# Reordered block-Strassen GEMM schedule, with one weight-block addition moved to an accumulating DMA and the full split depth used at every call

A Trainium2 kernel in Tile, reviewed for correctness before it was run.

## The reference

~~~python
import math
import jax, jax.numpy as jnp
from jax import lax
import numpy as np
D_MODEL = 2048
BATCH = 1
SEQ = 256
DEPTH = 1
N_MEM = 256
MIX_W = D_MODEL // 2
GLA_HEADS = 4
GLA_DV = MIX_W // GLA_HEADS
GLA_DK = GLA_DV // 2
GLA_RANK = 16
GLA_TAU = 16.0
GLA_CHUNK = 64
SB_HEADS = 8
SB_DH = MIX_W // SB_HEADS
SB_BLOCK = 128
MEM_HEADS = 4
MEM_DH = MIX_W // MEM_HEADS
N_BRANCH = 3
D_FF = int(math.ceil(8 * D_MODEL / 3 / 256) * 256)
EPS = 1e-6
SPLIT_SIZES = [
    GLA_HEADS * GLA_DK,
    GLA_HEADS * GLA_DK,
    GLA_HEADS * GLA_DV,
    GLA_HEADS * GLA_DV,
    GLA_RANK,
    SB_HEADS * SB_DH,
    SB_HEADS * SB_DH,
    SB_HEADS * SB_DH,
    MEM_HEADS * MEM_DH,
    N_BRANCH * D_MODEL,
]
IN_W = int(sum(SPLIT_SIZES))
SPLIT_POINTS = [int(p) for p in np.cumsum(SPLIT_SIZES)[:-1]]
kernel_name = "hybrid_gla_stickbreaking_memxattn_gated"
def rmsnorm(x, g):
    xf = x.astype(jnp.float32)
    y = xf * lax.rsqrt(jnp.mean(xf * xf, axis=-1, keepdims=True) + EPS)
    return (y * g.astype(jnp.float32)).astype(x.dtype)
def gla_mixer(q, k, v, log_a):
    B, T, H, dk = q.shape
    dv = v.shape[-1]
    N = T // GLA_CHUNK
    def chunk(a):
        return a.astype(jnp.float32).reshape(B, N, GLA_CHUNK, H, a.shape[-1]).transpose(0, 3, 1, 2, 4)
    qc = chunk(q) * (dk ** -0.5)
    kc, vc, gc = chunk(k), chunk(v), chunk(log_a)
    b = jnp.cumsum(gc, axis=3)
    b_last = b[:, :, :, -1:, :]
    q_e = qc * jnp.exp(b)
    k_e = kc * jnp.exp(-b)
    k_d = kc * jnp.exp(b_last - b)
    decay = jnp.exp(b_last[:, :, :, 0, :])
    causal = jnp.tril(jnp.ones((GLA_CHUNK, GLA_CHUNK), dtype=bool))
    s = jnp.where(causal, jnp.einsum('bhncd,bhnsd->bhncs', q_e, k_e), 0.0)
    o_intra = jnp.einsum('bhncs,bhnsv->bhncv', s, vc)
    def step(S, inp):
        qe, kd, vv, dec = inp
        o = jnp.einsum('bhcd,bhdv->bhcv', qe, S)
        S = S * dec[..., :, None] + jnp.einsum('bhcd,bhcv->bhdv', kd, vv)
        return S, o
    xs = (jnp.moveaxis(q_e, 2, 0), jnp.moveaxis(k_d, 2, 0), jnp.moveaxis(vc, 2, 0), jnp.moveaxis(decay, 2, 0))
    S0 = jnp.zeros((B, H, dk, dv), jnp.float32)
    _, o_inter = lax.scan(step, S0, xs)
    o = o_intra + jnp.moveaxis(o_inter, 0, 2)
    return o.transpose(0, 2, 3, 1, 4).reshape(B, T, H, dv)
def stick_breaking_mixer(q, k, v):
    B, T, H, d = q.shape
    NB = T // SB_BLOCK
    scale = d ** -0.5
    qt = q.transpose(0, 2, 1, 3)
    kt = k.transpose(0, 2, 1, 3)
    vt = v.transpose(0, 2, 1, 3)
    idx = jnp.arange(SB_BLOCK)
    later = (idx[:, None] > idx[None, :]).astype(jnp.float32)
    outs = []
    for i in range(NB):
        L = (i + 1) * SB_BLOCK
        qi = qt[:, :, i * SB_BLOCK:L]
        kb = kt[:, :, :L]
        vb = vt[:, :, :L]
        z = jnp.einsum('bhqd,bhkd->bhqk', qi, kb).astype(jnp.float32) * scale
        mask = jnp.arange(L)[None, :] < (i * SB_BLOCK + idx)[:, None]
        l = jnp.where(mask, jax.nn.log_sigmoid(-z), 0.0).reshape(B, H, SB_BLOCK, i + 1, SB_BLOCK)
        within = jnp.einsum('bhqnj,js->bhqns', l, later)
        tot = jnp.sum(l, axis=-1)
        after = lax.cumsum(tot, axis=3, reverse=True) - tot
        rest = (within + after[..., None]).reshape(B, H, SB_BLOCK, L)
        A = jnp.where(mask, jnp.exp(jax.nn.log_sigmoid(z) + rest), 0.0)
        outs.append(jnp.einsum('bhqk,bhkd->bhqd', A.astype(vb.dtype), vb))
    out = jnp.concatenate(outs, axis=2)
    return out.transpose(0, 2, 1, 3).reshape(B, T, H * d)
def memory_mixer(q, mem_k, mem_v):
    B, T, H, d = q.shape
    s = jnp.einsum('bthd,bmhd->bhtm', q, mem_k).astype(jnp.float32) * (d ** -0.5)
    p = jax.nn.softmax(s, axis=-1)
    o = jnp.einsum('bhtm,bmhd->bthd', p.astype(mem_v.dtype), mem_v)
    return o.reshape(B, T, H * d)
def setup_inputs(seed: int = 0) -> dict:
    key = jax.random.key(seed)
    ks = jax.random.split(key, 24)
    L, D = DEPTH, D_MODEL
    def w(k, shape, fan_in):
        return jax.random.normal(k, shape, jnp.float32) * (fan_in ** -0.5)
    def gain(k, shape):
        return 1.0 + 0.02 * jax.random.normal(k, shape, jnp.float32)
    return {
        "x": jax.random.normal(ks[0], (BATCH, SEQ, D), jnp.float32),
        "mem": jax.random.normal(ks[1], (BATCH, N_MEM, D), jnp.float32),
        "attn_norm": gain(ks[2], (L, D)),
        "w_in": w(ks[3], (L, D, IN_W), D),
        "gla_w_a2": w(ks[4], (L, GLA_RANK, GLA_HEADS * GLA_DK), GLA_RANK),
        "gla_b_a": 0.1 * jax.random.normal(ks[5], (L, GLA_HEADS * GLA_DK), jnp.float32),
        "gla_out_norm": gain(ks[6], (L, GLA_DV)),
        "w_br_gla": w(ks[7], (L, GLA_HEADS * GLA_DV, D), GLA_HEADS * GLA_DV),
        "sb_q_norm": gain(ks[8], (L, SB_DH)),
        "sb_k_norm": gain(ks[9], (L, SB_DH)),
        "w_br_sb": w(ks[10], (L, SB_HEADS * SB_DH, D), SB_HEADS * SB_DH),
        "mem_norm": gain(ks[11], (L, D)),
        "w_mem_kv": w(ks[12], (L, D, 2 * MEM_HEADS * MEM_DH), D),
        "mem_q_norm": gain(ks[13], (L, MEM_DH)),
        "mem_k_norm": gain(ks[14], (L, MEM_DH)),
        "w_br_mem": w(ks[15], (L, MEM_HEADS * MEM_DH, D), MEM_HEADS * MEM_DH),
        "w_o": w(ks[16], (L, D, D), D),
        "ffn_norm": gain(ks[17], (L, D)),
        "w_gate_up": w(ks[18], (L, D, 2 * D_FF), D),
        "w_down": w(ks[19], (L, D_FF, D), D_FF),
    }
def reference(x, mem, attn_norm, w_in, gla_w_a2, gla_b_a, gla_out_norm, w_br_gla,
              sb_q_norm, sb_k_norm, w_br_sb, mem_norm, w_mem_kv, mem_q_norm, mem_k_norm,
              w_br_mem, w_o, ffn_norm, w_gate_up, w_down):
    B, T, D = x.shape
    M = mem.shape[1]
    for l in range(DEPTH):
        h = rmsnorm(x, attn_norm[l])
        proj = h @ w_in[l]
        (gq, gk, gv, gr, ga1, sq, sk, sv, mq, gates) = jnp.split(proj, SPLIT_POINTS, axis=-1)
        log_a = jax.nn.log_sigmoid((ga1 @ gla_w_a2[l] + gla_b_a[l]).astype(jnp.float32)) / GLA_TAU
        o_gla = gla_mixer(gq.reshape(B, T, GLA_HEADS, GLA_DK), gk.reshape(B, T, GLA_HEADS, GLA_DK),
                          gv.reshape(B, T, GLA_HEADS, GLA_DV), log_a.reshape(B, T, GLA_HEADS, GLA_DK))
        o_gla = rmsnorm(o_gla, gla_out_norm[l]).reshape(B, T, GLA_HEADS * GLA_DV).astype(x.dtype)
        y_gla = (o_gla * jax.nn.silu(gr)) @ w_br_gla[l]
        q_sb = rmsnorm(sq.reshape(B, T, SB_HEADS, SB_DH), sb_q_norm[l])
        k_sb = rmsnorm(sk.reshape(B, T, SB_HEADS, SB_DH), sb_k_norm[l])
        y_sb = stick_breaking_mixer(q_sb, k_sb, sv.reshape(B, T, SB_HEADS, SB_DH)) @ w_br_sb[l]
        mem_kv = rmsnorm(mem, mem_norm[l]) @ w_mem_kv[l]
        m_k, m_v = jnp.split(mem_kv, 2, axis=-1)
        m_k = rmsnorm(m_k.reshape(B, M, MEM_HEADS, MEM_DH), mem_k_norm[l])
        m_v = m_v.reshape(B, M, MEM_HEADS, MEM_DH)
        q_m = rmsnorm(mq.reshape(B, T, MEM_HEADS, MEM_DH), mem_q_norm[l])
        y_mem = memory_mixer(q_m, m_k, m_v) @ w_br_mem[l]
        g = jax.nn.sigmoid(gates.reshape(B, T, N_BRANCH, D))
        merged = g[:, :, 0] * y_gla + g[:, :, 1] * y_sb + g[:, :, 2] * y_mem
        x = x + merged @ w_o[l]
        h2 = rmsnorm(x, ffn_norm[l])
        gate, up = jnp.split(h2 @ w_gate_up[l], 2, axis=-1)
        x = x + (jax.nn.silu(gate) * up) @ w_down[l]
    return x
_drawn_inputs = setup_inputs
def setup_inputs(seed=0):
    import zlib
    import numpy as np
    out = dict(_drawn_inputs(seed))
    spreads = {}
    factors = {'attn_norm': 3.408,
     'gla_b_a': 4.056,
     'gla_out_norm': 8.0,
     'sb_q_norm': 29.378,
     'sb_k_norm': 25.3,
     'mem_norm': 8.0,
     'mem_q_norm': 8.0,
     'mem_k_norm': 8.0,
     'ffn_norm': 12.112}
    for name, (base, spread) in spreads.items():
        noise = np.random.default_rng([zlib.crc32(name.encode()), seed]).standard_normal(out[name].shape)
        drawn = base * np.exp(spread * noise) if base else spread * noise
        out[name] = __import__('jax').numpy.asarray(drawn.astype(out[name].dtype))
    for name, factor in factors.items():
        out[name] = (out[name] * factor).astype(out[name].dtype)
    return out
~~~

## The kernel before

This version passed the check below.

~~~python
from contextlib import ExitStack
import numpy as np
import concourse.bass as bass
import concourse.tile as tile
from concourse import mybir
from concourse._compat import with_exitstack
F32 = mybir.dt.float32
F32R = mybir.dt.float32r
I32 = mybir.dt.int32
AF = mybir.ActivationFunctionType
ALU = mybir.AluOpType
AX = mybir.AxisListType
P = 128
T = 256
D = 2048
KD = D // P
NB = 512
KG = 4
MIX = 1024
GH, GDK, GDV, GR, GC = 4, 128, 256, 16, 64
SH, SD = 8, 128
MH, MD = 4, 256
FF = 5632
EPS = 1e-6
TAU = 16.0
SP = KG
PAD = 96
A_GA = 3072
O_GQ, O_GK, O_GV, O_GR, O_SQ = 0, 512, 1024, 2048, 3072
O_SK, O_SV, O_MQ, O_G = O_SQ + MIX, O_SQ + 2 * MIX, O_SQ + 3 * MIX, O_SQ + 4 * MIX
VECS = {
    "mem_norm": 16,
    "attn_norm": 16,
    "ffn_norm": 16,
    "mem_k_norm": 2,
    "mem_q_norm": 2,
    "gla_out_norm": 2,
    "sb_q_norm": 1,
    "sb_k_norm": 1,
}
C_ID, C_STRICT, C_CAUSAL = 0, P, 2 * P
C_R = 3 * P
R_LATER, R_ONES, R_TRI, R_REST, R_IND = (P * i for i in range(5))
R_W = R_IND + 2
C_W = C_R + R_W
def constants():
    i, j = np.arange(P)[:, None], np.arange(P)[None, :]
    same = (i // GC) == (j // GC)
    blocks = [
        i == j,
        i < j,
        (i <= j) & same,
        i > j,
        np.ones((P, P), bool),
        (i <= j) & same,
        (i > j) & same,
        (i // GC) == np.arange(P // GC)[None, :],
    ]
    scale = [1, 1, 1, 1, 1, 1 / TAU, 1 / TAU, 1 / TAU]
    return np.concatenate([b.astype(np.float32) * np.float32(s) for b, s in zip(blocks, scale)], 1)
@with_exitstack
def trunk(ctx: ExitStack, tc: tile.TileContext, a, out):
    nc = tc.nc
    PS = bass.MemoryType.PSUM
    dve, act, pe = nc.vector, nc.scalar, nc.tensor
    const = ctx.enter_context(tc.tile_pool(name="const", bufs=1))
    IT = 2 * NB
    dram = ctx.enter_context(tc.tile_pool(name="dram", bufs=1, space=bass.MemoryType.DRAM))
    free_raw, splits, turn = [], [], [0]
    def widen(name, raw, w):
        pool = ctx.enter_context(tc.tile_pool(name=name, bufs=1, side="right", reuse_waits="tile"))
        free_raw.extend([(pool, raw)] * raw)
        splits.extend([(pool, w)] * w)
    pad = ctx.enter_context(tc.tile_pool(name="pad", bufs=1, side="right"))
    pad.tile([P, PAD], F32, name="pad")
    widen("ring1", 3, 4)
    small = ctx.enter_context(tc.tile_pool(name="small", bufs=2))
    main = ctx.enter_context(tc.tile_pool(name="main", bufs=1))
    xpool = ctx.enter_context(tc.tile_pool(name="xpool", bufs=1))
    ps = ctx.enter_context(tc.tile_pool(name="ps", bufs=4, space=PS))
    def acc():
        return ps.tile([P, NB], F32, tag="acc", name="acc", bufs=4)
    def tmp():
        return ps.tile([P, NB], F32, tag="tmp", name="tmp", bufs=4)
    background = []
    def step():
        while background:
            try:
                return next(background[0])
            except StopIteration:
                background.pop(0)
    def flush():
        while background:
            step()
    def pipelined(stages, n, gap):
        for r in range(n + gap * (len(stages) - 1)):
            for i in reversed(range(len(stages))):
                j = r - gap * i
                if 0 <= j < n:
                    stages[i](j)
                    yield
    def split(hi, lo, src, scale=None):
        if scale is None:
            act.copy(hi, src)
            dve.tensor_tensor(lo, src, hi.bitcast(F32), op=ALU.subtract)
        else:
            act.activation(hi, src, AF.Copy, scale=scale)
            dve.scalar_tensor_tensor(lo, src, scale, hi.bitcast(F32), op0=ALU.mult, op1=ALU.subtract)
    def rsqrt_mean(ss, n, width):
        m = small.tile([P, width], F32, name="rs_m", bufs=4)
        dve.tensor_scalar(m[:], ss, 1.0 / n, EPS, op0=ALU.mult, op1=ALU.add)
        h = small.tile([P, width], I32, name="rs_h", bufs=4)
        dve.tensor_scalar(h[:], m[:].bitcast(I32), 1, None, op0=ALU.logical_shift_right)
        yi = small.tile([P, width], I32, name="rs_i", bufs=4)
        dve.tensor_scalar(yi[:], h[:], float(0x5F3759DF), -1.0, op0=ALU.subtract, op1=ALU.mult)
        y = yi[:].bitcast(F32)
        for k in range(4):
            t = small.tile([P, width], F32, name="rs_t", bufs=4)
            dve.scalar_tensor_tensor(t[:], y, -0.5, y, op0=ALU.mult, op1=ALU.mult)
            dve.tensor_tensor(t[:], t[:], m[:], op=ALU.mult)
            yn = small.tile([P, width], F32, name=f"rs_y{k}", bufs=4)
            dve.scalar_tensor_tensor(yn[:], t[:], 1.5, y, op0=ALU.add, op1=ALU.mult)
            y = yn[:]
        return y
    def loads():
        slot = free_raw.pop(0)
        buf = slot[0].tile([P, KG, NB], F32, tag="raw", name="raw", bufs=slot[1])
        return buf, lambda: free_raw.append(slot)
    def parts():
        turn[0] += 1
        pool, n = splits[turn[0] % len(splits)]
        return [pool.tile([P, IT], F32R, tag=f"w{x}", name=f"w{x}", bufs=n) for x in "hl"]
    def piece():
        return kit.tile([P, NB], F32, tag="cv", name="cv", bufs=8)
    def gemm(xs, w, c0, row0=0, first=(), load=nc.sync.dma_start):
        o = [acc() for _ in range(2)]
        nk = len(xs)
        sizes = list(first)
        sizes += [min(KG, nk - k) for k in range(sum(sizes), nk, KG)]
        k0 = 0
        for n in sizes:
            xp = [x() if callable(x) else x for x in xs[k0 : k0 + n]]
            raw, done = loads()
            r0 = row0 + k0
            load(raw[:, :n], w[c0 // NB, :, r0 : r0 + n])
            for g in range(0, n, 2):
                m = min(2, n - g)
                wh, wl = (x[:].rearrange("p (k n) -> p k n", k=2) for x in parts())
                split(wh[:, :m], wl[:, :m], raw[:, g : g + m])
                if g + m == n:
                    done()
                for t in range(2):
                    s = slice(t * P, (t + 1) * P)
                    for j in range(m):
                        xh, xl = xp[g + j]
                        k = k0 + g + j
                        pe.matmul(o[t][:], xh[:, s], wh[:, j], start=k == 0, stop=False)
                        pe.matmul(o[t][:], xh[:, s], wl[:, j], start=False, stop=False)
                        pe.matmul(o[t][:], xl[:, s], wh[:, j], start=False, stop=k == nk - 1)
                step()
            k0 += n
        return o
    def sgemm(xs, forms, w, blks, p, row0=0, late=False):
        nk = len(xs)
        o = {(t, j): acc() for t in range(2) for j in range(2)}
        x0, x1 = tmp(), tmp()
        c, q, loaded, begun = {}, {}, {}, set()
        def load(j, k):
            raw, done = loads()
            n = min(KG, nk - k)
            nc.sync.dma_start(raw[:, :n], w[blks[j], :, row0 + k : row0 + k + n])
            return raw, done
        def mm(dst, xp, wh, wl, last):
            xh, xl = xp
            pe.matmul(dst[:], xh, wh, start=id(dst) not in begun, stop=False, skip_group_check=True)
            begun.add(id(dst))
            pe.matmul(dst[:], xh, wl, start=False, stop=False, skip_group_check=True)
            pe.matmul(dst[:], xl, wh, start=False, stop=last, skip_group_check=True)
        def half(raw, g):
            wh, wl = (x[:].rearrange("p (k n) -> p k n", k=2) for x in parts())
            split(wh, wl, raw[:, g : g + 2])
            return wh, wl
        def prod(dst, left, b, last, *sums):
            for g in range(0, p, 2):
                for to, of in sums:
                    x, y = (q[i][0][:, g : g + 2] for i in (to, of))
                    dve.tensor_tensor(x, x, y, op=ALU.add)
                wh, wl = half(q[b][0], g)
                for i in range(2):
                    mm(dst, left[g + i], wh[:, i], wl[:, i], last and g + i == p - 1)
                step()
        def single(h, t):
            return [[x[:, t * P : (t + 1) * P] for x in xs[h * SP + i]] for i in range(SP)]
        def formed(f):
            return [[x[:, f, i] for x in forms] for i in range(SP)]
        def put(at, *src):
            if late:
                c[at] = piece()
                dst = c[at][:]
            else:
                dst = o[at][:]
                begun.add(id(o[at]))
            if len(src) == 1:
                act.copy(dst, src[0][:])
            else:
                dve.tensor_tensor(dst, src[0][:], src[1][:], op=ALU.subtract)
        def fetch(i, j, k):
            q[i] = load(j, k)
            loaded.update({(j, k + g): (q[i][0], g, None) for g in range(p, SP, 2)})
        def p1():
            fetch(21, 0, SP)
            prod(x0, single(1, 0), 21, False)
            put((0, 0), x0)
        def p2(last):
            fetch(11, 0, 0)
            prod(o[0, 0], single(0, 0), 11, last)
        def p3(last):
            if 12 not in q:
                fetch(12, 1, 0)
            prod(o[0, 1], formed(0), 12, last)
        def q4(last):
            prod(o[1, 0], single(0, 1), 11, last, (11, 21))
        def p5():
            fetch(22, 1, SP)
            prod(x1, formed(1), 21, True, (21, 22))
            c["p5"] = piece()
            act.copy(c["p5"][:], x1[:])
        def p6():
            if 12 not in q:
                fetch(12, 1, 0)
            prod(x0, formed(2), 21, False, (22, 12), (21, 12))
            put((0, 1), c["p5"], x0)
        def p7():
            prod(x0, formed(3), 22, True)
            put((1, 0), x0)
            put((1, 1), c["p5"], x0)
        def rest(j, k, last):
            if (j, k) not in loaded:
                raw, done = load(j, k)
                loaded.update({(j, k + g): (raw, g, done if g or k + 2 == nk else None) for g in (0, 2)})
            raw, g, done = loaded[j, k]
            wh, wl = half(raw, g)
            if done:
                done()
            for t in range(2):
                for i in range(2):
                    xp = [x[:, t * P : (t + 1) * P] for x in xs[k + i]]
                    mm(o[t, j], xp, wh[:, i], wl[:, i], (t, j) in last and i == 1)
            step()
        r0, r1 = ([(rest, j, k) for k in range(2 * SP, nk, 2)] for j in range(2))
        l21, l22, l11, l12 = (
            [(rest, j, k + g) for g in range(p, SP, 2)] for j, k in ((0, SP), (1, SP), (0, 0), (1, 0))
        )
        a, b, e, f, g, h, i = ((x,) for x in (p1, p2, p3, q4, p5, p6, p7))
        if late:
            seq = [a, *l21, b, *l11, *r0[:2], *r1[:2], g, *l22, e, *l12, *r0[2:3], h, *r0[3:], i, f, *r1[2:]]
        else:
            seq = [a, g, h, b, i, e, *l22, *l12, f, *l21, *l11, *r0, *r1]
        uses = {21: [a, g, h, f, *l21], 22: [g, h, i, *l22], 11: [b, f, *l11], 12: [h, e, *l12]}
        into = {p2: [(0, 0)], p3: [(0, 1)], q4: [(1, 0)]}
        todo = [into.get(x[0], [(t, x[1]) for t in range(2)] if len(x) > 1 else []) for x in seq]
        gone = []
        for n, (what, *args) in enumerate(seq):
            left = {at for later in todo[n + 1 :] for at in later}
            last = [at for at in todo[n] if at not in left]
            what(*args, *([last] if args else [bool(last)] if what in into else []))
            for x, by in uses.items():
                if (what, *args) in by and not any(y in by for y in seq[n + 1 :]):
                    q[x][1]()
            for j in range(2):
                if j not in gone and (p7,) not in seq[n + 1 :] and not {(0, j), (1, j)} & left:
                    gone.append(j)
                    def result(t, j=j):
                        if late:
                            dve.tensor_tensor(c[t, j][:], o[t, j][:], c[t, j][:], op=ALU.add)
                            return c[t, j][:]
                        return o[t, j][:]
                    yield j, result
    def make_forms(parts, place):
        def add(dst, a, b, op=ALU.add):
            dve.tensor_tensor(dst, a, b, op=op)
        def make():
            a = {}
            for k in range(2):
                for i in range(2):
                    at = piece()
                    a[i, k] = at[:].rearrange("p (k t) -> p k t", k=SP)
                    n = 0
                    for h, l in parts:
                        m = h.shape[1]
                        lo, hi = max(k * SP, n), min((k + 1) * SP, n + m)
                        if lo < hi:
                            add(
                                a[i, k][:, lo - k * SP : hi - k * SP],
                                *(x[:, lo - n : hi - n, i * P : (i + 1) * P].bitcast(F32) for x in (h, l)),
                            )
                        n += m
                yield
            a11, a12, a21, a22 = a[0, 0], a[0, 1], a[1, 0], a[1, 1]
            add(a21, a22, a21, ALU.subtract)
            add(a22, a12, a22, ALU.subtract)
            add(a12, a21, a12, ALU.subtract)
            add(a11, a11, a12)
            yield
            for f, s in enumerate((a11, a21, a12, a22)):
                split(place[0][:, f], place[1][:, f], s)
                if f % 2:
                    yield
        background.append(make())
        return place
    def transpose(dst, src):
        pe.transpose(dst, src, ident)
    def load_T(tiles, src, gain, stage):
        have, at = set(), []
        for h, l in tiles:
            at += [(h[:, k], l[:, k]) for k in range(h.shape[1])]
        def chunk(k):
            if k not in have:
                g, G = (k, 1) if k < 2 else (k // 2 * 2, 2)
                have.update(range(g, g + G))
                r = stage.tile([P, 2, T], F32, name="xraw", tag="xraw", bufs=6)
                (nc.scalar if g == 0 and src is a["memT"] else nc.sync).dma_start(
                    r[:, :G], src[g * P : (g + G) * P, :].rearrange("(g p) t -> p g t", p=P)
                )
                if g == 0 and src is a["memT"]:
                    first()
                for j in range(G):
                    split(*at[g + j], r[:, j], gain[:, g + j : g + j + 1])
            return at[k]
        return [lambda k=k: chunk(k) for k in range(KD)]
    def token_rstd(name, src, r, n):
        ss = const.tile([P, 2], F32, name=f"{name}_ss")
        for t in range(2):
            raw, done = loads()
            x = raw[:].rearrange("p g n -> p (g n)")
            nc.sync.dma_start(x, src[t * P : (t + 1) * P, :])
            act.activation(x, x, AF.Square, accum_out=ss[:, t : t + 1])
            done()
            yield
        y = rsqrt_mean(ss[:], D, 2)
        dve.tensor_copy(r[:], y)
        dve.tensor_scalar(n[:], y, -1.0, None, op0=ALU.mult)
    def evac(dst, o, rstd):
        for t in range(2):
            act.activation(dst[:, t], o[t][:], AF.Copy, scale=rstd[:, t : t + 1])
    def project(dst, xs, w, c0, rstd):
        for n in range(0, MIX, NB):
            evac(dst[:, :, n : n + NB], gemm(xs, w, c0 + n), rstd)
    def normed_T(dst, src, heads, dim, gain, scratch):
        ss = small.tile([P, 2, heads], F32, name="hn_ss")
        for t in range(2):
            for n in range(0, MIX, NB):
                sq = scratch()
                act.activation(sq[:], src[:, t, n : n + NB], AF.Square)
                dve.tensor_reduce(
                    ss[:, t, n // dim : (n + NB) // dim],
                    sq[:].rearrange("p (h d) -> p h d", d=dim),
                    axis=AX.X,
                    op=ALU.add,
                )
            yield
        y = rsqrt_mean(ss[:].rearrange("p t h -> p (t h)"), dim, 2 * heads)
        for t in range(2):
            v = src[:, t].rearrange("p (h d) -> p h d", h=heads)
            dve.tensor_tensor(
                v, v, y[:, t * heads : (t + 1) * heads].unsqueeze(2).to_broadcast([P, heads, dim]), op=ALU.mult
            )
            yield
        yield
        e = dim // P
        for c in range(0, 8, 2 * e):
            for q in range(e):
                p = tmp()
                for i in range(2):
                    ch = c + q + i * e
                    for t in range(2):
                        transpose(p[:, i * T + t * P : i * T + (t + 1) * P], src[:, t, ch * P : (ch + 1) * P])
                d = dst[:, c + q : c + q + e + 1 : e, :]
                dve.tensor_scalar(
                    d, p[:].rearrange("p (c t) -> p c t", c=2), gain[:, q : q + 1], None, op0=ALU.mult
                )
                yield
    w_in, w_kv = a["w_in"], a["w_mem_kv"]
    vecs = const.tile([P, sum(VECS.values())], F32, name="vecs")
    def first():
        nc.scalar.dma_start(vecs[:], a["vecs"])
        act.preload_act_table_set("natural_log_exp_and_others")
    gain, i = {}, 0
    for n, cols in VECS.items():
        gain[n] = vecs[:, i : i + cols]
        i += cols
    g_mem, g_attn, g_ffn = gain["mem_norm"], gain["attn_norm"], gain["ffn_norm"]
    g_mk, g_mq, g_sk = gain["mem_k_norm"], gain["mem_q_norm"], gain["sb_k_norm"]
    g_gla = gain["gla_out_norm"]
    opool = tc.alloc_tile_pool(name="opool", bufs=2)
    sec = tc.alloc_tile_pool(name="sec", bufs=1)
    def section(name, tag):
        return sec.tile([P, 2, MIX], F32, tag=tag, name=name)
    def pair(name):
        t = main.tile([P, 2, 2, MIX], F32, tag="resid", name=name)
        return t[:, 0], t[:, 1]
    def chunks(t):
        return t.rearrange("p a b -> p (a b)").rearrange("p (c t) -> p c t", c=8)
    mk, mkT = section("mk", "a"), chunks(section("mkT", "b")[:])
    mv, mqT = pair("mv_mqT")
    mqT = chunks(mqT)
    mempool = tc.alloc_tile_pool(name="mempool", bufs=2)
    zeros = mempool.tile([P, NB], mybir.dt.bfloat16, name="zeros", bufs=1)
    dve.memset(zeros[:], 0.0)
    idle = tmp()
    for _ in range(8):
        pe.matmul(idle[:], zeros[:, :P], zeros[:], start=True, stop=True)
    def outT():
        return [opool.tile([P, 8, T], F32R, tag=f"o{x}", name=f"o{x}") for x in "hl"]
    mems = load_T([outT(), outT()], a["memT"], g_mem, mempool)
    cst = const.tile([P, C_R], F32, name="cst")
    cr = const.tile([P, R_W], F32R, name="cr")
    r_mem, nr_mem, r_x, nr_x = (const.tile([P, 2], F32, name=n) for n in ("r_mem", "nr_mem", "r_x", "nr_x"))
    def load_consts():
        raw, done = loads()
        r = raw[:].rearrange("p g n -> p (g n)")
        nc.sync.dma_start(r[:, :C_W], a["consts"])
        act.copy(cst[:], r[:, :C_R])
        act.copy(cr[:], r[:, C_R:C_W])
        done()
        yield
    o = gemm(mems, w_kv, 0, first=(1, 1, 2))
    ident = cst[:, C_ID : C_ID + P]
    strict = cst[:, C_STRICT : C_STRICT + P]
    causal = cst[:, C_CAUSAL : C_CAUSAL + P]
    xtiles = [xpool.tile([P, KD, T], F32R, name=f"xT{x}", tag=f"xT{x}") for x in "hl"]
    xs = load_T([xtiles], a["xT"], g_attn, mempool)
    ind = cr[:, R_IND : R_IND + 2]
    later, ones, tri, rest = (cr[:, i : i + P] for i in (R_LATER, R_ONES, R_TRI, R_REST))
    g_sqs = const.tile([P, 1], F32, name="g_sqs")
    dve.tensor_scalar(g_sqs[:], gain["sb_q_norm"], SD**-0.5, None, op0=ALU.mult)
    background += [token_rstd("mem", a["mem"], r_mem, nr_mem), load_consts()]
    o1 = gemm(mems, w_kv, NB)
    flush()
    evac(mk[:, :, :NB], o, r_mem)
    evac(mk[:, :, NB:], o1, r_mem)
    def load_x():
        for k in range(0, KD, 2):
            xs[k]()
            yield
    background.append(normed_T(mkT, mk, MH, MD, g_mk, lambda: mempool.tile([P, NB], F32, name="hn_sq", tag="hn")))
    background.append(load_x())
    background.append(token_rstd("x", a["x"], r_x, nr_x))
    project(mv, mems, w_kv, MIX, r_mem)
    flush()
    xs = [x() for x in xs]
    mempool.release()
    att = tc.alloc_tile_pool(name="att", bufs=2)
    def ring(tag, bufs, dtype=F32):
        return att.tile([P, NB], dtype, tag=tag, name=tag, bufs=bufs)
    def ra():
        return ring("ra", 4)
    def rb():
        return ring("rb", 2)
    def rc():
        return ring("rc", 2, F32R)
    def rd():
        return ring("rd", 2, F32R)
    o_mem = outT()
    m_pr, m_prT = {}, {}
    def m_scores(h):
        s = tmp()
        sv = s[:].rearrange("p (t m) -> p t m", t=2)
        for t in range(2):
            for e in range(2):
                c = 2 * h + e
                pe.matmul(sv[:, t], mqT[:, c, t * P : (t + 1) * P], mkT[:, c, :], start=e == 0, stop=e == 1)
        mx = small.tile([P, 2], F32, name="mx")
        dve.tensor_reduce(mx[:], sv, axis=AX.X, op=ALU.max)
        dve.tensor_scalar(mx[:], mx[:], -(MD**-0.5), None, op0=ALU.mult)
        m_pr[h] = pr = ra()[:].rearrange("p (a b) -> p a b", a=2)
        sm = small.tile([P, 2], F32, name="sm")
        for t in range(2):
            act.activation(
                pr[:, t], sv[:, t], AF.Exp, bias=mx[:, t : t + 1], scale=MD**-0.5, accum_out=sm[:, t : t + 1]
            )
        dve.reciprocal(sm[:], sm[:])
        for t in range(2):
            dve.tensor_scalar(pr[:, t], pr[:, t], sm[:, t : t + 1], None, op0=ALU.mult)
    def m_turn(h):
        pr = m_pr.pop(h)
        pt = tmp()
        for m in range(2):
            for t in range(2):
                transpose(pt[:, m * T + t * P : m * T + (t + 1) * P], pr[:, t, m * P : (m + 1) * P])
        m_prT[h] = prT = rb()[:].rearrange("p (a b) -> p a b", a=2)
        act.copy(prT.rearrange("p m t -> p (m t)"), pt[:])
    def m_out(h):
        prT = m_prT.pop(h)
        o = tmp()
        for e in range(2):
            for m in range(2):
                pe.matmul(
                    o[:, e * T : (e + 1) * T],
                    mv[:, m, h * MD + e * P : h * MD + (e + 1) * P],
                    prT[:, m],
                    start=m == 0,
                    stop=m == 1,
                )
        split(*(x[:, 2 * h : 2 * h + 2].rearrange("p c t -> p (c t)") for x in o_mem), o[:])
    mq = section("mq", "d")
    project(mq, xs, w_in, O_MQ, r_x)
    background.append(normed_T(mqT, mq, MH, MD, g_mq, ra))
    background.append(pipelined((m_scores, m_turn, m_out), MH, 1))
    sq = section("sq", "a")
    project(sq, xs, w_in, O_SQ, r_x)
    sk = section("sk", "d")
    sqT = None
    evac(sk[:, :, :NB], gemm(xs, w_in, O_SK), r_x)
    flush()
    skT, sv_ = pair("skT_sv")
    skT = chunks(skT)
    sqT = chunks(section("sqT", "b")[:])
    background.append(normed_T(sqT, sq, SH, SD, g_sqs, ra))
    evac(sk[:, :, NB:], gemm(xs, w_in, O_SK + NB), r_x)
    background.append(normed_T(skT, sk, SH, SD, g_sk, ra))
    project(sv_, xs, w_in, O_SV, r_x)
    o_sb = outT()
    W = 3 * P
    def diagonal(x):
        return x[:, :W].rearrange("p (b q) -> p b q", b=3)[:, 0:3:2, :]
    strict2 = strict.unsqueeze(1).to_broadcast([P, 2, P])
    s_l, s_n = {}, {}
    def s_scores(h):
        z = tmp()
        pe.matmul(z[:, 0:T], skT[:, h, 0:P], sqT[:, h, :], start=True, stop=True)
        pe.matmul(z[:, T:W], skT[:, h, P:T], sqT[:, h, P:T], start=True, stop=True)
        s_l[h] = ls = ra()
        act.activation(ls[:, :W], z[:, :W], AF.Abs)
        act.activation(ls[:, :W], ls[:, :W], AF.Exp, scale=-1.0)
        act.activation(ls[:, :W], ls[:, :W], AF.Ln, bias=1.0)
        nl = rb()
        dve.scalar_tensor_tensor(nl[:, :W], z[:, :W], 0.0, ls[:, :W], op0=ALU.max, op1=ALU.add)
        dve.scalar_tensor_tensor(ls[:, :W], z[:, :W], 0.0, ls[:, :W], op0=ALU.min, op1=ALU.subtract)
        dve.tensor_tensor(diagonal(nl), diagonal(nl), strict2, op=ALU.mult)
        s_n[h] = nh, nlo = rc(), rd()
        split(nh[:, :W], nlo[:, :W], nl[:, :W])
    def s_rest(h):
        ls = s_l[h]
        r = tmp()
        for i, n in enumerate(s_n.pop(h)):
            pe.matmul(r[:, :W], later, n[:, :W], start=i == 0, stop=False)
            pe.matmul(r[:, P:T], ones, n[:, T:W], start=False, stop=i == 1)
        dve.tensor_tensor(ls[:, :W], ls[:, :W], r[:, :W], op=ALU.subtract)
        act.activation(ls[:, :W], ls[:, :W], AF.Exp)
        dve.tensor_tensor(diagonal(ls), diagonal(ls), strict2, op=ALU.mult)
    def s_out(h):
        ls = s_l.pop(h)
        o = tmp()
        pe.matmul(o[:, 0:T], sv_[:, 0, h * SD : (h + 1) * SD], ls[:, 0:T], start=True, stop=False)
        pe.matmul(o[:, P:T], sv_[:, 1, h * SD : (h + 1) * SD], ls[:, T:W], start=False, stop=True)
        split(o_sb[0][:, h], o_sb[1][:, h], o[:, :T])
    flush()
    background.append(pipelined((s_scores, s_rest, s_out), SH, 1))
    gqk, gv = section("gqk", "a"), section("gv", "d")
    project(gqk, xs, w_in, O_GQ, r_x)
    project(gv, xs, w_in, O_GV, r_x)
    a2 = att.tile([GR, 512], F32, name="a2", bufs=1)
    nc.scalar.dma_start(a2[:], a["gla_w_a2"])
    ba = att.tile([P, 512], F32, name="ba", bufs=1)
    nc.scalar.dma_start(ba[:], a["gla_b_a"])
    raw, done = loads()
    raw = raw[:].rearrange("p g n -> p (g n)").rearrange("p (k n) -> p k n", k=KD)
    nc.sync.dma_start(raw, a["w_ga"])
    p = tmp()
    for k0 in range(0, KD, 8):
        hi, lo = (x[:].rearrange("p (k n) -> p k n", k=8) for x in parts())
        split(hi, lo, raw[:, k0 : k0 + 8])
        if k0 == 8:
            done()
        for j in range(8):
            xh, xl = xs[k0 + j]
            pe.matmul(p[:, :T], hi[:, j], xh, start=k0 + j == 0, stop=False)
            pe.matmul(p[:, :T], hi[:, j], xl, start=False, stop=False)
            pe.matmul(p[:, :T], lo[:, j], xh, start=False, stop=k0 + j == KD - 1)
    gaT = att.tile([GR, T], F32, name="gaT", bufs=1)
    dve.tensor_copy(gaT[:], p[:GR, :T])
    flush()
    def sigmoid(dst, o, t, table):
        if table:
            act.activation(dst, o, AF.Sigmoid, scale=r_x[:, t : t + 1])
        else:
            act.activation(dst, o, AF.Exp, scale=nr_x[:, t : t + 1])
            dve.tensor_scalar(dst, dst, 3e38, None, op0=ALU.min)
            act.activation(dst, dst, AF.Ln, bias=1.0)
            act.activation(dst, dst, AF.Exp, scale=-1.0)
    def gate():
        return att.tile([P, NB], F32, tag="sg", name="sg", bufs=2)[:]
    S = [att.tile([P, GDV], F32, name=f"S{h}", bufs=1) for h in range(GH)]
    o_gla, g_og = [], []
    causal4 = causal.bitcast(I32).unsqueeze(1).to_broadcast([P, GH, P])
    gr = section("gr", "b")
    def gla():
        for t in range(2):
            u = tmp()
            pe.matmul(u[:], gaT[:, t * P : (t + 1) * P], a2[:], start=True, stop=True)
            ls = ra()
            dve.scalar_tensor_tensor(ls[:], u[:], r_x[:, t : t + 1], ba[:], op0=ALU.mult, op1=ALU.add)
            e = rb()
            act.activation(e[:], ls[:], AF.Abs)
            act.activation(e[:], e[:], AF.Exp, scale=-1.0)
            act.activation(e[:], e[:], AF.Ln, bias=1.0)
            dve.scalar_tensor_tensor(ls[:], ls[:], 0.0, e[:], op0=ALU.min, op1=ALU.subtract)
            lh, ll = rc(), rd()
            split(lh[:], ll[:], ls[:])
            yield
            yield
            yield
            b, bl, dc = tmp(), tmp(), tmp()
            for dst, w in ((b, tri), (bl, rest)):
                pe.matmul(dst[:], w, lh[:], start=True, stop=False)
                pe.matmul(dst[:], w, ll[:], start=False, stop=True)
            for h in range(GH):
                for i, l in enumerate((lh, ll)):
                    pe.matmul(
                        dc[:, 2 * h : 2 * h + 2], l[:, h * GDK : (h + 1) * GDK], ind, start=i == 0, stop=i == 1
                    )
            qe, ke, kd = ra(), ra(), ra()
            act.activation(qe[:], b[:], AF.Exp)
            act.activation(ke[:], b[:], AF.Exp, scale=-1.0)
            act.activation(kd[:], bl[:], AF.Exp)
            dec = small.tile([P, 2 * GH], F32, name="g_dec")
            act.activation(dec[:], dc[:, : 2 * GH], AF.Exp)
            dve.scalar_tensor_tensor(qe[:], gqk[:, t, :512], GDK**-0.5, qe[:], op0=ALU.mult, op1=ALU.mult)
            dve.tensor_tensor(ke[:], gqk[:, t, 512:], ke[:], op=ALU.mult)
            dve.tensor_tensor(kd[:], gqk[:, t, 512:], kd[:], op=ALU.mult)
            yield
            yield
            turned = []
            for src in (qe, ke):
                p = tmp()
                for h in range(GH):
                    transpose(p[:, h * P : (h + 1) * P], src[:, h * GDK : (h + 1) * GDK])
                turned.append(rb()[:].rearrange("p (h t) -> p h t", h=GH))
                dve.tensor_copy(turned[-1].rearrange("p h t -> p (h t)"), p[:])
                yield
            qeT, keT = turned
            yield
            p = tmp()
            for h in range(GH):
                pe.matmul(p[:, h * P : (h + 1) * P], keT[:, h], qeT[:, h], start=True, stop=True)
            sT = ra()[:].rearrange("p (h t) -> p h t", h=GH)
            nc.gpsimd.memset(sT, 0.0)
            dve.copy_predicated(sT, causal4, p[:].rearrange("p (h t) -> p h t", h=GH))
            yield
            yield
            og = opool.tile([P, GH, GDV], F32, name="g_og", tag="g_og")
            ss = small.tile([P, GH], F32, name="g_ss")
            o = [tmp(), tmp()]
            ov = [o[h // 2][:, h % 2 * GDV : (h % 2 + 1) * GDV] for h in range(GH)]
            vh = [gv[:, t, h * GDV : (h + 1) * GDV] for h in range(GH)]
            for c in range(2):
                s = slice(c * GC, (c + 1) * GC)
                for h in range(GH):
                    if c == 0:
                        pe.matmul(ov[h], sT[:, h], vh[h], start=h % 2 == 0, stop=False, skip_group_check=True)
                    if (t, c) != (0, 0):
                        pe.matmul(ov[h][s], qeT[:, h, s], S[h][:], start=False, stop=c == 1, skip_group_check=True)
                if (t, c) != (1, 1):
                    d = [tmp(), tmp()]
                    for h in range(GH):
                        dh = d[h // 2][:, h % 2 * GDV : (h % 2 + 1) * GDV]
                        pe.matmul(dh, kd[s, h * GDK : (h + 1) * GDK], vh[h][s], start=True, stop=True)
                        if (t, c) == (0, 0):
                            dve.tensor_copy(S[h][:], dh)
                        else:
                            f = dec[:, 2 * h + c : 2 * h + c + 1]
                            dve.scalar_tensor_tensor(S[h][:], S[h][:], f, dh, op0=ALU.mult, op1=ALU.add)
                    yield
                    yield
            for h in range(GH):
                act.activation(og[:, h], ov[h], AF.Square, accum_out=ss[:, h : h + 1])
                dve.tensor_copy(og[:, h], ov[h])
            y = rsqrt_mean(ss[:], GDV, GH)
            yield
            dve.tensor_tensor(og[:], og[:], y.unsqueeze(2).to_broadcast([P, GH, GDV]), op=ALU.mult)
            yield
            ogf = og[:].rearrange("p h d -> p (h d)")
            dve.tensor_tensor(ogf, ogf, gr[:, t], op=ALU.mult)
            yield
            g_og.append(ogf)
    def gla_T():
        o_gla.extend(outT())
        for t, ogf in enumerate(g_og):
            for c in range(0, 8, 4):
                for e_ in range(2):
                    p = tmp()
                    for q in range(2):
                        ch = c + e_ + 2 * q
                        transpose(p[:, q * P : (q + 1) * P], ogf[:, ch * P : (ch + 1) * P])
                    split(
                        *(x[:, c + e_ : c + e_ + 3 : 2, t * P : (t + 1) * P] for x in o_gla),
                        p[:, :T].rearrange("p (c t) -> p c t", c=2),
                        g_gla[:, e_ : e_ + 1],
                    )
                    yield
    for n in range(0, MIX, NB):
        o = gemm(xs, w_in, O_GR + n)
        if n == 0:
            background.append(gla())
        for t in range(2):
            sg = gate()
            sigmoid(sg, o[t][:], t, False)
            v = gr[:, t, n : n + NB]
            act.activation(v, o[t][:], AF.Copy, scale=r_x[:, t : t + 1])
            dve.tensor_tensor(v, v, sg, op=ALU.mult)
    def to_chunks(src, n, hi, lo, gain):
        yield
        for c in range(0, 4, 2):
            p = tmp()
            for q in range(2):
                for t in range(2):
                    i = n + (c + q) * P
                    transpose(p[:, q * T + t * P : q * T + (t + 1) * P], src[t][:, i : i + P])
            if gain is None:
                split(*(x[:, c : c + 2].rearrange("p c t -> p (c t)") for x in (hi, lo)), p[:])
            else:
                for q in range(2):
                    i = n // P + c + q
                    split(hi[:, c + q], lo[:, c + q], p[:, q * T : (q + 1) * T], gain[:, i : i + 1])
            yield
    merged = main.tile([P, 2, D], F32, name="merged", tag="resid")
    def merge(g, y, n, first):
        for t in range(2):
            m = merged[:, t, n : n + NB]
            if first:
                dve.tensor_tensor(m, y[t][:], g[t], op=ALU.mult)
            else:
                dve.tensor_tensor(g[t], y[t][:], g[t], op=ALU.mult)
                dve.tensor_tensor(m, m, g[t], op=ALU.add)
    def pairs(t):
        return [(t[0][:, k], t[1][:, k]) for k in range(8)]
    xo = pairs(o_mem)
    for n in range(0, D, NB):
        g = gemm(xs, w_in, O_G + n)
        sg = [gate() for _ in range(2)]
        for t in range(2):
            sigmoid(sg[t], g[t][:], t, False)
        merge(sg, gemm(xo, a["w_br_mem"], n), n, True)
    flush()
    att.release()
    sec.release()
    widen("ring2", 2, 1)
    kit = mrg = tc.alloc_tile_pool(name="mrg", bufs=1, reuse_waits="tile")
    def form_tiles(name):
        return [kit.tile([P, 4, SP, P], F32R, name=f"{name}{x}", bufs=1) for x in "hl"]
    sx = make_forms([xtiles], form_tiles("sx"))
    background.append(gla_T())
    tm, later_on = [], []
    for b, w_br in ((1, "w_br_sb"), (0, "w_br_gla")):
        if b == 0:
            flush()
        xo = pairs((o_gla, o_sb)[b])
        for n0 in range(0, D, 2 * NB):
            gs = []
            k = (b * D + n0) // NB
            for _, result in sgemm(xs, sx, a["w_gate"], (k, k + 1), 4, late=b == 1 and n0 == 0):
                gs.append([piece()[:] for t in range(2)])
                for t in range(2):
                    act.activation(gs[-1][t], result(t), AF.Sigmoid, scale=r_x[:, t : t + 1])
            if b == 0 and n0 > 0:
                sm_ = make_forms(tm[:1], form_tiles("sx"))
            for n, g in zip((n0, n0 + NB), gs):
                merge(g, gemm(xo, a[w_br], n), n, False)
                if b == 0:
                    if n == n0:
                        tm.append(outT())
                    part = [x[:, n // NB % 2 * 4 : n // NB % 2 * 4 + 4] for x in tm[-1]]
                    (background if len(tm) == 1 else later_on).append(
                        to_chunks([merged[:, t] for t in range(2)], n, *part, None)
                    )
    background += later_on
    ms = pairs(tm[0]) + pairs(tm[1])
    hh = xpool.tile([P, KD, T], F32R, name="hh", tag="xTh")
    hl = xpool.tile([P, KD, T], F32R, name="hl", tag="xTl")
    x2 = None
    x2d = dram.tile([P, 2, D], F32, name="x2d")
    ss = small.tile([P, 2, 4], F32, name="x2_ss", bufs=1)
    for n0 in range(0, D, 2 * NB):
        xr = []
        for n in (n0, n0 + NB):
            xr.append(opool.tile([P, 2, NB], F32, name="xr", tag="g_og"))
            nc.sync.dma_start(xr[-1][:], a["x"][:, n : n + NB].rearrange("(t p) n -> p t n", p=P))
        for j, result in sgemm(ms, sm_, a["w_o"], (n0 // NB, n0 // NB + 1), 2, late=n0 == 0):
            if x2 is None:
                x2 = main.tile([P, 2, D], F32, name="x2", tag="resid")
            n = n0 + j * NB
            for t in range(2):
                v = x2[:, t, n : n + NB]
                dve.tensor_tensor(v, result(t), xr[j][:, t], op=ALU.add)
                act.activation(xr[j][:, t], v, AF.Square, accum_out=ss[:, t, n // NB : n // NB + 1])
                nc.gpsimd.dma_start(x2d[:, t, n : n + NB], v)
            k = n // P
            background.append(
                to_chunks([x2[:, t] for t in range(2)], n, hh[:, k : k + 4], hl[:, k : k + 4], g_ffn)
            )
    hs = [(hh[:, k], hl[:, k]) for k in range(KD)]
    s2 = small.tile([P, 2], F32, name="s2")
    dve.tensor_reduce(s2[:], ss[:], axis=AX.X, op=ALU.add)
    r2 = const.tile([P, 2], F32, name="r2")
    dve.tensor_copy(r2[:], rsqrt_mean(s2[:], D, 2))
    mrg.release()
    opool.release()
    kit = ctx.enter_context(tc.tile_pool(name="ffn", bufs=1, reuse_waits="tile"))
    widen("ring3", 0, 1)
    sf = make_forms([(hh, hl)], form_tiles("sf"))
    NF = FF // NB
    for part in (range(0, 4), range(4, 8), range(8, NF)):
        fs, tiles = [], []
        for i in part:
            for j, result in sgemm(hs, sf, a["w_gate_up"], (i, NF + i), 2 if i % 4 == 2 or i == 0 else 4, late=i == 0):
                if j == 0:
                    g = [piece()[:] for t in range(2)]
                    for t in range(2):
                        act.activation(g[t], result(t), AF.Silu, scale=r2[:, t : t + 1])
                    continue
                u = [piece()[:] for t in range(2)]
                for t in range(2):
                    dve.scalar_tensor_tensor(u[t], result(t), r2[:, t : t + 1], g[t], op0=ALU.mult, op1=ALU.mult)
            f = [kit.tile([P, 4, T], F32R, name=f"f{x}", bufs=4) for x in "hl"]
            background.append(to_chunks(u, 0, *f, None))
            tiles.append(f)
            fs += [(f[0][:, k], f[1][:, k]) for k in range(4)]
            if len(tiles) == 2:
                sd = main.tile([P, 2, 4, SP, P], F32R, name="sd", tag="resid")
                sd = make_forms(tiles, [sd[:, 0], sd[:, 1]])
        final = part[-1] == NF - 1
        if final:
            x2s = [kit.tile([P, D], F32, tag=f"sf{x}", name="x2s", bufs=1) for x in "hl"]
            for t in range(2):
                nc.gpsimd.dma_start(x2s[t][:], x2d[:, t])
        def stored(n, result, width=NB):
            for t in range(2):
                for c in range(0, NB, width):
                    v = x2s[t][:, n + c : n + c + width]
                    dve.tensor_tensor(v, v, result(t)[:, c : c + width], op=ALU.add)
                    nc.sync.dma_start(out[t * P : (t + 1) * P, n + c : n + c + width], v)
        for n0 in range(0, D, 2 * NB):
            if final and n0 > 0:
                for n in (n0, n0 + NB):
                    o = gemm(fs, a["w_down"], n, row0=4 * part[0])
                    stored(n, lambda t: o[t], NB // 2 if n + NB == D else NB)
                continue
            blks = (n0 // NB, n0 // NB + 1)
            for j, result in sgemm(fs, sd, a["w_down"], blks, 2 if final else 4, row0=4 * part[0]):
                n = n0 + j * NB
                if final:
                    stored(n, result)
                    continue
                for t in range(2):
                    v = piece()
                    act.copy(v[:], result(t))
                    nc.gpsimd.dma_start(x2d[:, t, n : n + NB], v[:], accum_op=ALU.add)
def kernel(**inputs):
    import concourse.bacc as bacc
    from concourse.bass_utils import run_bass_kernel_spmd
    def cols(v):
        return np.ascontiguousarray(v.reshape(-1, P).T)
    v = {k: np.asarray(x)[0] for k, x in inputs.items()}
    arrays = {
        "x": v["x"],
        "xT": np.ascontiguousarray(v["x"].T),
        "mem": v["mem"],
        "memT": np.ascontiguousarray(v["mem"].T),
        "gla_b_a": np.ascontiguousarray(np.broadcast_to(v["gla_b_a"], (P, v["gla_b_a"].size))),
        "consts": constants(),
    }
    def tiled(w):
        k, n = w.shape
        return np.ascontiguousarray(w.reshape(k // P, P, n // NB, NB).transpose(2, 1, 0, 3))
    w = v["w_in"]
    arrays["w_ga"] = np.ascontiguousarray(w[:, A_GA : A_GA + P].reshape(KD, P, P).transpose(1, 0, 2))
    w = np.concatenate([w[:, :A_GA], w[:, A_GA + GR :]], 1)
    arrays["w_in"] = tiled(np.concatenate([w[:, :O_G], w[:, O_G + 2 * D :]], 1))
    arrays["w_gate"] = tiled(w[:, O_G : O_G + 2 * D])
    arrays["gla_w_a2"] = v["gla_w_a2"]
    arrays["vecs"] = np.concatenate([cols(v[n]) for n in VECS], 1)
    for n in ("w_mem_kv", "w_br_gla", "w_br_sb", "w_br_mem"):
        arrays[n] = tiled(v[n])
    arrays["w_o"] = tiled(v["w_o"])
    arrays["w_gate_up"] = tiled(v["w_gate_up"])
    arrays["w_down"] = tiled(v["w_down"])
    nc = bacc.Bacc("TRN2", target_bir_lowering=False, num_devices=1)
    a = {
        n: nc.dram_tensor(f"in_{n}", x.shape, mybir.dt.from_np(x.dtype), kind="ExternalInput").ap()
        for n, x in arrays.items()
    }
    out = nc.dram_tensor("out", (T, D), F32, kind="ExternalOutput").ap()
    with tile.TileContext(nc) as tc:
        trunk(tc, a, out)
    r = run_bass_kernel_spmd(nc, [{f"in_{n}": x for n, x in arrays.items()}], core_ids=[0])
    return r.results[0]["out"][None]
~~~

## The change

The change takes work off the Vector engine in `sgemm` so that every call can use the seven-product scheme over the whole of its first eight K chunks (`p` = 4). The sum B22 + B12 is formed by an accumulating DMA on the GpSimd queue. Plain K-chunk products are placed between the seven products, so the matmul engine has work while weight sums and copies finish. The second token block's corrections wait in SBUF and are added when its result is read, so its PSUM bank can start with ordinary matmuls.

~~~diff
--- before.py
+++ after.py
@@ -193,9 +193,9 @@
             return [[x[:, t * P : (t + 1) * P] for x in xs[h * SP + i]] for i in range(SP)]
         def formed(f):
             return [[x[:, f, i] for x in forms] for i in range(SP)]
         def put(at, *src):
-            if late:
+            if late or at[0]:
                 c[at] = piece()
                 dst = c[at][:]
             else:
                 dst = o[at][:]
@@ -227,9 +227,10 @@
             act.copy(c["p5"][:], x1[:])
         def p6():
             if 12 not in q:
                 fetch(12, 1, 0)
-            prod(x0, formed(2), 21, False, (22, 12), (21, 12))
+            nc.gpsimd.dma_start(q[22][0][:, :p], q[12][0][:, :p], accum_op=ALU.add)
+            prod(x0, formed(2), 21, False, (21, 12))
             put((0, 1), c["p5"], x0)
         def p7():
             prod(x0, formed(3), 22, True)
             put((1, 0), x0)
@@ -252,11 +253,13 @@
             [(rest, j, k + g) for g in range(p, SP, 2)] for j, k in ((0, SP), (1, SP), (0, 0), (1, 0))
         )
         a, b, e, f, g, h, i = ((x,) for x in (p1, p2, p3, q4, p5, p6, p7))
         if late:
-            seq = [a, *l21, b, *l11, *r0[:2], *r1[:2], g, *l22, e, *l12, *r0[2:3], h, *r0[3:], i, f, *r1[2:]]
+            seq = [a, *l21, b, *l11, *r0, *r1[:1], (flush,), g, *l22, *r1[1:2], h, e, *l12, *r1[2:3], i, f, *r1[3:]]
+        elif p == SP:
+            seq = [a, g, *r0[:2], h, *r0[2:], e, *r1[:2], i, b, *r1[2:3], f, *r1[3:]]
         else:
-            seq = [a, g, h, b, i, e, *l22, *l12, f, *l21, *l11, *r0, *r1]
+            seq = [a, *l21, g, *r0[:2], h, *r0[2:], e, *l12, *r1[:1], i, *l22, b, *l11, *r1[1:3], f, *r1[3:]]
         uses = {21: [a, g, h, f, *l21], 22: [g, h, i, *l22], 11: [b, f, *l11], 12: [h, e, *l12]}
         into = {p2: [(0, 0)], p3: [(0, 1)], q4: [(1, 0)]}
         todo = [into.get(x[0], [(t, x[1]) for t in range(2)] if len(x) > 1 else []) for x in seq]
         gone = []
@@ -270,9 +273,9 @@
             for j in range(2):
                 if j not in gone and (p7,) not in seq[n + 1 :] and not {(0, j), (1, j)} & left:
                     gone.append(j)
                     def result(t, j=j):
-                        if late:
+                        if (t, j) in c:
                             dve.tensor_tensor(c[t, j][:], o[t, j][:], c[t, j][:], op=ALU.add)
                             return c[t, j][:]
                         return o[t, j][:]
                     yield j, result
@@ -785,9 +788,9 @@
         xr = []
         for n in (n0, n0 + NB):
             xr.append(opool.tile([P, 2, NB], F32, name="xr", tag="g_og"))
             nc.sync.dma_start(xr[-1][:], a["x"][:, n : n + NB].rearrange("(t p) n -> p t n", p=P))
-        for j, result in sgemm(ms, sm_, a["w_o"], (n0 // NB, n0 // NB + 1), 2, late=n0 == 0):
+        for j, result in sgemm(ms, sm_, a["w_o"], (n0 // NB, n0 // NB + 1), 4, late=n0 == 0):
             if x2 is None:
                 x2 = main.tile([P, 2, D], F32, name="x2", tag="resid")
             n = n0 + j * NB
             for t in range(2):
@@ -812,9 +815,9 @@
     NF = FF // NB
     for part in (range(0, 4), range(4, 8), range(8, NF)):
         fs, tiles = [], []
         for i in part:
-            for j, result in sgemm(hs, sf, a["w_gate_up"], (i, NF + i), 2 if i % 4 == 2 or i == 0 else 4, late=i == 0):
+            for j, result in sgemm(hs, sf, a["w_gate_up"], (i, NF + i), 4, late=i == 0):
                 if j == 0:
                     g = [piece()[:] for t in range(2)]
                     for t in range(2):
                         act.activation(g[t], result(t), AF.Silu, scale=r2[:, t : t + 1])
@@ -846,9 +849,9 @@
                     o = gemm(fs, a["w_down"], n, row0=4 * part[0])
                     stored(n, lambda t: o[t], NB // 2 if n + NB == D else NB)
                 continue
             blks = (n0 // NB, n0 // NB + 1)
-            for j, result in sgemm(fs, sd, a["w_down"], blks, 2 if final else 4, row0=4 * part[0]):
+            for j, result in sgemm(fs, sd, a["w_down"], blks, 4, row0=4 * part[0]):
                 n = n0 + j * NB
                 if final:
                     stored(n, result)
                     continue
~~~

## The check

The check is the build for the chip, then a run in the instruction-level simulator with its race detector on. The run must end, and the outputs must be finite and agree with the reference within bounds. The ways it can end:

A. it passes
B. a data race: two accesses to the same memory (SBUF, PSUM or DRAM) that nothing orders, a PSUM bank conflict among them
C. a semaphore race: a wait that different increments can meet, or an increment or clear that is not ordered with a wait and can change what the wait sees
D. deadlock or hang: instructions wait on each other for ever, whether the build finds the cycle, the simulator stops, or the run times out
E. NaN or inf turns up in an output or on the way
F. wrong values: finite, but they differ from the reference by more than the check allows
G. a read of memory that was never written or still holds another tile's data, or an access out of bounds
H. the build refuses the kernel: no space, an operand or instruction that the hardware rules do not allow, or a check of the builder such as low-precision accumulation
I. the chip stops the program with an error

## The review, before the run

**Algebra.** The left forms are f0 = A11+A22−A21−A12, f1 = A22−A21, f2 = A22−A21−A12 and f3 = A12−A22.
- `p6` needs q21 = B21+B22+B12, and `p7` needs q22 = B22+B12.
- `p5` must read the original q22, and `q4` must read the full q21.
- Both live sequences keep g (`p5`) before h (`p6`), h before i (`p7`), and h before f (`q4`).
- Expanding the blocks gives C12 = p5−x0+p3, C21 = x0+q4 and C22 = p5−x0, all correct.

**Accumulating DMA.** This is the new line `nc.gpsimd.dma_start(q[22][0][:, :p], q[12][0][:, :p], accum_op=ALU.add)`.
- It must follow both loads and the `p5` Vector reads of q22, and precede the `p7` split. All of these are tracked tile accesses (WAW, RAW, WAR).
- q12 is only read by others in that time: the (21,12) sum and the `p3` split.
- Both sides are fp32, so there is no cast, and accumulation is on GpSimd as required.
- Each partition moves 4·512 = 2048 elements. The Trainium skill's page "DMA: Bandwidth & Descriptors" gives 2048 as the inline adder's maximum, so this sits exactly on the limit. It also treats SBUF as a legal accumulate destination.

**PSUM seeds.** `put` now seeds only o[0,0] and o[0,1], and only when not late.
- o[0,0] is seeded in a, before any `rest`. o[0,1] is seeded in h, before e and every r1 entry. No seed overwrites a partial sum.
- o[1,0] and o[1,1] open with `start=id(dst) not in begun`, and their corrections sit in `c`.
- Seeding relies on written bits left set. Every earlier `acc` user writes all 512 columns on 128 partitions, as in the passing version.

**Result called once.** `result` now adds in place whenever `(t, j) in c`, so a second call would double the addition. Every `sgemm` consumer calls it once per t. `stored` with a narrower width is used only with the `gemm` lambda.

**Order of j.** Gate/up needs j = 0 first. With nk = 16, `r1[3:]` follows f, so j = 0 is yielded first. With nk = 12 (final `w_down`), j = 1 comes out after i, and `stored` accepts either order.

**Raw slots.** Five exist, and an empty list would raise at `pop(0)`.
- Non-late peak is 4: 21, 22, 12 and one rest.
- Late peak is 4: 21, 11, 22 with a rest, or with 12.
- Each release comes after the last program-order use.

**`cv` pieces (8).**
- Non-late adds c[1,0] and c[1,1] to p5; with g and u live the peak is about 5.
- Late peaks at 6.
- Four `gs` plus four `make_forms` pieces reach 8 in the last merge, as before, because c's pieces are dead by then.

**Background producers.** The late order now runs all of r0 early, so chunks 8–15 must already be traced.
- `w_o`: a and b give 4 steps. Chunks 8–9 are written at step 2, 10–11 at step 3, 12–13 at step 5 and 14–15 at step 6. The reads come after 4, 5, 6 and 7 steps.
- Gate/up i = 0: one step is already spent, so chunks 8–15 are written at steps 1, 2, 4 and 5. The reads are again after 4 to 7.
- Forms: `(flush,)` precedes g, so `formed(1)` is always written first. It has no arguments and no entry in `into`, so it is called as plain `flush()`.
- `w_down`: the pending `to_chunks` needs 3 steps, and a and g give 4.

**PSUM `tmp`.** x0 and x1 leave two banks, and each background item uses one at a time.

**Stop flags.** `last` is recomputed from the new sequence, so the final writer of each bank still stops its group.

**Numerics.** Depth 4 was already used for gates and most gate/up blocks, so little extra error is expected.

The accumulating DMA deserves the least trust: SBUF to SBUF, 2048 elements per row, a form not used here before. No ordering, counting or layout fault was found.

Chances: A 82%, B 4%, C 1%, D 3%, E 1%, F 3%, G 2%, H 3%, I 1%.

Forecast: A.

## The result

The version passed the check. It also gave the right result on a Trainium2 chip.

## An earlier try

An earlier version of this change read memory that it had not written, or went out of bounds:

~~~text
RuntimeError: Attempt to read data for sbuf tensor sfh_7402 (id: 1221) accessed memory that's potentially conflicting with
  - oh_6565 (line 417, id: 1076)
~~~

From that version to this one:

~~~diff
--- before.py
+++ after.py
@@ -254,7 +254,7 @@
         )
         a, b, e, f, g, h, i = ((x,) for x in (p1, p2, p3, q4, p5, p6, p7))
         if late:
-            seq = [a, *l21, b, *l11, *r0[:2], *r1[:2], g, *l22, e, *l12, *r0[2:3], h, *r0[3:], i, f, *r1[2:]]
+            seq = [a, *l21, b, *l11, *r0, *r1[:1], (flush,), g, *l22, *r1[1:2], h, e, *l12, *r1[2:3], i, f, *r1[3:]]
         elif p == SP:
             seq = [a, g, *r0[:2], h, *r0[2:], e, *r1[:2], i, b, *r1[2:3], f, *r1[3:]]
         else:
~~~

## Which parts matter

Each of these was run through the same check:

- the change without its part at lines 197 to 197 (from `if late:`) of the kernel before: gave wrong values ("output 0 (1, 256, 2048): relative error 6.290e-01 (under 2e-2 is asked for); farthest at (0, 161, 264): 94.65361785888672 for -326.4114990234375")
- the change without its part at lines 231 to 231 (from `prod(x0, formed(2), 21, False, (22, 12), (21, 12))`) of the kernel before: passed the check
- the change without its part at lines 256 to 258 (from `seq = [a, *l21, b, *l11, *r0[:2], *r1[:2], g, *l22, e, *l12, *r0[2:3],`) of the kernel before: passed the check

## Why

**Background producers against the late sequence.** This is the riskiest place, and the earlier try decides it. Tile orders accesses in traced order, so a read traced before its producing generator has been stepped gets no write to wait for.

The reads concerned are the `formed(1)` matmuls of `p5` (g) in the gate/up call `i == 0`. `make_forms` writes forms 0 and 1 at its fourth step. Two `to_chunks` generators from the second `w_o` call stand ahead of it.

In the `p == SP` order, `w_o` yields j = 0 after `f`, and only `*r1[3:]` follows. One step of the first `to_chunks` is therefore spent before gate/up begins. The remaining steps are:
- Steps 1–2 finish the first `to_chunks`.
- Steps 3–5 run the second.
- Steps 6–8 form the sums and differences.
- Step 9 writes forms 0 and 1.

The earlier try kept `seq = [a, *l21, b, *l11, *r0[:2], *r1[:2], g, ...` for late calls. With p = 4, `l21` and `l11` are empty, so a and b give 4 steps and the four rests give 4. That is 8 steps before g, one short. The tool named exactly that tile: `sfh_7402`, over memory of `oh_6565`.

The passing version has `*r0, *r1[:1], (flush,), g`: 4 + 4 + 1 = 9 steps, and then `flush` empties the queue whatever the count.

The run without the sequence change fits the same count. The old non-late order ends in all of `*r1`, four steps after j = 0. The first `to_chunks` is then already done, and forms 0 and 1 are written at step 7 against 8 available. So the old late order passed beside the old non-late order and failed beside the new one.

Chunks 8–15, which the early `*r0` reads, are written at steps 1, 2, 4 and 5 in gate/up and 2, 3, 5 and 6 in `w_o`. They are read after 4, 5, 6 and 7 steps.

**Corrections for the second token block.** In the `p == SP` order, all of r0 and `r1[:2]` run before `p7`. Those rests open o[1,0] and o[1,1] and add into them.

If `put` still copied into `o[at]` there, it would overwrite those partial sums. The run with `if late:` restored shows wrong values, with a relative error of 6.290e-01 and its farthest point at row 161, in the second token block.

`if late or at[0]:` sends these corrections to `c`, and `if (t, j) in c:` adds them back when the result is read. Restoring only the old sequences passed: holding the corrections in `c` is correct with either order, while the new order requires it.

**PSUM seeds that remain.** In the `p == SP` order o[0,0] is seeded in a and o[0,1] in h, each before any product or rest for that bank. Moving an r1 entry ahead of h in that order would let the `put` overwrite it; not run. The late order does place `*r1[:1]` ahead of h, but there `put` writes to `c`.

**Accumulating DMA.** It follows both loads and `p5`'s reads of q22, and precedes `p7`'s split of q22. All are tile accesses traced in that order. Placing it after both loads but ahead of `p5`'s reads of q22 would feed B22 + B12 into `p5`; not run. The run with the Vector sum `(22, 12)` restored also passed, so the DMA moves work and is not needed for correctness.

**Not settled.** No run has the new late order without `(flush,)`. By the count, 9 steps would be just enough. The raw-slot peak of 4 out of 5 rests on reading.

## On a chip

A simulator pass by itself leaves open whether PSUM written-bits left by earlier matmuls let the engine-seeded o[0,0] and o[0,1] accumulate on silicon, and whether an SBUF-to-SBUF accumulating DMA at 2048 elements per row behaves as modelled; the Trainium skill's pages "PSUM — Partial Sum Buffer" and "DMA: Bandwidth & Descriptors" describe both mechanisms. Here the result reports the right output on a Trainium2 chip; nothing shown covers repeated runs or other data.

## The review in hindsight

The forecast was right. The deciding step was under background producers: "`(flush,)` precedes g, so `formed(1)` is always written first", together with the step counts for chunks 8–15. The earlier try failed on a read of the form tiles, so the review looked in the right place, though for the forms it relied on `flush` and made no count. The review also noted that the corrections for o[1,0] and o[1,1] sit in `c` and that no seed overwrites a partial sum; the run with `if late:` restored shows that the new order needs this.

One weakness lies in the emphasis. The review called the accumulating DMA the place that "deserves the least trust", yet the version with the Vector sum restored and the one with the DMA both pass. But for `(flush,)`, the thin place would have been the step budget before g. Counting `make_forms` behind the two `to_chunks` would have shown 9 steps needed and 9 given even before `flush`. It would also have shown that the new non-late order had used up the slack of the old one.

## What to carry to other kernels

When producers are generators advanced one step per consumer iteration, a reordering upstream can change how many steps are already spent. Recount steps needed against steps given before each read, across calls. Where the queue is drained explicitly before the read instead, check that the producer is already queued, that its own inputs are written and that its tiles have slots. When a schedule moves accumulations ahead of a copy that seeds the same PSUM elements, the copy overwrites them; check for this, and if it happens hold that term elsewhere and add it when the result is read.
